# Kernel tail: last 512-column output chunk, residual, final RMS norm and stores split by token tile

A Trainium2 kernel in raw Bass, reviewed for correctness before it was run.

## The reference

~~~python
import jax, jax.numpy as jnp
from jax import lax
import numpy as np
D_MODEL = 2048
BATCH = 1
SEQ = 256
DEPTH = 1
CHUNK = 64
EPS = 1e-6
POOL_WIDTH = 1024
POOL_WINDOWS = (2, 4, 8, 16)
N_POOL_GROUPS = 4
POOL_GROUP = POOL_WIDTH // N_POOL_GROUPS
N_Q_HEADS = 16
N_KV_HEADS = 4
HEAD_DIM = 64
ATTN_WIDTH = N_Q_HEADS * HEAD_DIM
KV_WIDTH = N_KV_HEADS * HEAD_DIM
WINDOW = 128
WINDOW_CHUNKS = WINDOW // CHUNK
CONV_WIDTH = 1024
CONV_KERNEL = 31
N_BRANCHES = 3
IN_SPLITS = (POOL_WIDTH, POOL_WIDTH, ATTN_WIDTH, KV_WIDTH, KV_WIDTH, ATTN_WIDTH,
             CONV_WIDTH, CONV_WIDTH, CONV_WIDTH, N_BRANCHES * D_MODEL)
IN_WIDTH = 2 * POOL_WIDTH + 2 * ATTN_WIDTH + 2 * KV_WIDTH + 3 * CONV_WIDTH + N_BRANCHES * D_MODEL
kernel_name = "hybrid_pool_swa_conformer_parallel"
def rms_norm(x, g):
    xf = x.astype(jnp.float32)
    y = xf * lax.rsqrt(jnp.mean(xf * xf, axis=-1, keepdims=True) + EPS)
    return y.astype(x.dtype) * g
def layer_norm(x, g, b):
    xf = x.astype(jnp.float32)
    mu = jnp.mean(xf, axis=-1, keepdims=True)
    var = jnp.mean(jnp.square(xf - mu), axis=-1, keepdims=True)
    return ((xf - mu) * lax.rsqrt(var + EPS)).astype(x.dtype) * g + b
def multiscale_pool(u, pool_w, pool_scale):
    B, S, _ = u.shape
    ug = u.astype(jnp.float32).reshape(B, S, N_POOL_GROUPS, POOL_GROUP)
    cs = jnp.cumsum(ug, axis=1)
    t = jnp.arange(S)
    means = []
    for gi, w in enumerate(POOL_WINDOWS):
        c_g = cs[:, :, gi]
        prev = jnp.pad(c_g, ((0, 0), (w, 0), (0, 0)))[:, :S]
        cnt = jnp.minimum(t + 1, w).astype(jnp.float32)[None, :, None]
        means.append((c_g - prev) / cnt)
    mixed = (jnp.stack(means, axis=2) - ug).astype(u.dtype)
    y = jnp.einsum('bsgc,gcd->bsgd', mixed, pool_w)
    return y.reshape(B, S, POOL_WIDTH) * pool_scale
def window_attention(q, k, v, sink):
    B, S = q.shape[:2]
    nc = S // CHUNK
    grp = N_Q_HEADS // N_KV_HEADS
    qc = q.reshape(B, nc, CHUNK, N_KV_HEADS, grp, HEAD_DIM)
    pad = WINDOW_CHUNKS * CHUNK
    def band(t):
        tp = jnp.pad(t, ((0, 0), (pad, 0), (0, 0), (0, 0)))
        tp = tp.reshape(B, nc + WINDOW_CHUNKS, CHUNK, N_KV_HEADS, HEAD_DIM)
        return jnp.concatenate([tp[:, i:i + nc] for i in range(WINDOW_CHUNKS + 1)], axis=2)
    kb, vb = band(k), band(v)
    s = jnp.einsum('bnqhgd,bnkhd->bnhgqk', qc, kb).astype(jnp.float32) * (HEAD_DIM ** -0.5)
    n_keys = (WINDOW_CHUNKS + 1) * CHUNK
    key_chunk = jnp.arange(nc)[:, None] - WINDOW_CHUNKS + jnp.arange(n_keys)[None, :] // CHUNK
    valid = (key_chunk >= 0)[None, :, None, None, None, :]
    s = jnp.where(valid, s, -jnp.inf)
    sk = sink.astype(jnp.float32).reshape(1, 1, N_KV_HEADS, grp, 1, 1)
    m = jnp.maximum(jnp.max(s, axis=-1, keepdims=True), sk)
    p = jnp.exp(s - m)
    denom = jnp.sum(p, axis=-1, keepdims=True) + jnp.exp(sk - m)
    p = (p / denom).astype(v.dtype)
    o = jnp.einsum('bnhgqk,bnkhd->bnqhgd', p, vb)
    return o.reshape(B, S, ATTN_WIDTH)
def conformer_conv(a, b, dw, dw_b, ln_g, ln_b, pw):
    g = a * jax.nn.sigmoid(b)
    gp = jnp.pad(g, ((0, 0), (CONV_KERNEL - 1, 0), (0, 0)))
    y = lax.conv_general_dilated(gp, dw[:, None, :], window_strides=(1,), padding='VALID',
                                 dimension_numbers=('NWC', 'WIO', 'NWC'),
                                 feature_group_count=CONV_WIDTH) + dw_b
    y = jax.nn.silu(layer_norm(y, ln_g, ln_b))
    return y @ pw
def setup_inputs(seed: int = 0) -> dict:
    key = jax.random.key(seed)
    ks = jax.random.split(key, 20)
    f32 = jnp.float32
    def nrm(k, shape, scale):
        return jax.random.normal(k, shape, f32) * scale
    L, D = DEPTH, D_MODEL
    return {
        "x": nrm(ks[0], (BATCH, SEQ, D), 1.0),
        "c": nrm(ks[1], (BATCH, D), 1.0),
        "norm_g": 1.0 + nrm(ks[2], (L, D), 0.05),
        "w_ada": nrm(ks[3], (L, D, 3 * D), 0.5 * D ** -0.5),
        "b_ada": nrm(ks[4], (L, 3 * D), 0.01),
        "w_in": nrm(ks[5], (L, D, IN_WIDTH), D ** -0.5),
        "pool_w": nrm(ks[6], (L, N_POOL_GROUPS, POOL_GROUP, POOL_GROUP), POOL_GROUP ** -0.5),
        "pool_scale": 1.0 + nrm(ks[7], (L, POOL_WIDTH), 0.1),
        "attn_sink": nrm(ks[8], (L, N_Q_HEADS), 1.0),
        "conv_dw": nrm(ks[9], (L, CONV_KERNEL, CONV_WIDTH), CONV_KERNEL ** -0.5),
        "conv_dw_b": nrm(ks[10], (L, CONV_WIDTH), 0.01),
        "conv_ln_g": 1.0 + nrm(ks[11], (L, CONV_WIDTH), 0.05),
        "conv_ln_b": nrm(ks[12], (L, CONV_WIDTH), 0.01),
        "conv_pw": nrm(ks[13], (L, CONV_WIDTH, CONV_WIDTH), CONV_WIDTH ** -0.5),
        "w_branch_pool": nrm(ks[14], (L, POOL_WIDTH, D), POOL_WIDTH ** -0.5),
        "w_branch_attn": nrm(ks[15], (L, ATTN_WIDTH, D), ATTN_WIDTH ** -0.5),
        "w_branch_conv": nrm(ks[16], (L, CONV_WIDTH, D), CONV_WIDTH ** -0.5),
        "w_out": nrm(ks[17], (L, D, D), D ** -0.5),
        "final_g": 1.0 + nrm(ks[18], (D,), 0.05),
    }
def reference(x, c, norm_g, w_ada, b_ada, w_in, pool_w, pool_scale, attn_sink, conv_dw, conv_dw_b,
              conv_ln_g, conv_ln_b, conv_pw, w_branch_pool, w_branch_attn, w_branch_conv, w_out,
              final_g):
    B, S, _ = x.shape
    split_idx = np.cumsum(IN_SPLITS)[:-1].tolist()
    c_act = jax.nn.silu(c)
    for l in range(DEPTH):
        mod = c_act @ w_ada[l] + b_ada[l]
        shift, scale, gate = jnp.split(mod, 3, axis=-1)
        h = rms_norm(x, norm_g[l]) * (1 + scale[:, None]) + shift[:, None]
        proj = h @ w_in[l]
        pool_u, pool_z, q, k, v, attn_z, conv_a, conv_b, conv_z, gates = jnp.split(proj, split_idx, axis=-1)
        y_pool = multiscale_pool(pool_u, pool_w[l], pool_scale[l]) * jax.nn.silu(pool_z)
        y_attn = window_attention(q.reshape(B, S, N_Q_HEADS, HEAD_DIM),
                                  k.reshape(B, S, N_KV_HEADS, HEAD_DIM),
                                  v.reshape(B, S, N_KV_HEADS, HEAD_DIM),
                                  attn_sink[l]) * jax.nn.silu(attn_z)
        y_conv = conformer_conv(conv_a, conv_b, conv_dw[l], conv_dw_b[l], conv_ln_g[l], conv_ln_b[l],
                                conv_pw[l]) * jax.nn.silu(conv_z)
        g_pool, g_attn, g_conv = jnp.split(jax.nn.sigmoid(gates), 3, axis=-1)
        merged = (g_pool * (y_pool @ w_branch_pool[l])
                  + g_attn * (y_attn @ w_branch_attn[l])
                  + g_conv * (y_conv @ w_branch_conv[l]))
        x = x + gate[:, None] * (merged @ w_out[l])
    return rms_norm(x, final_g)
_drawn_inputs = setup_inputs
def setup_inputs(seed=0):
    import zlib
    import numpy as np
    out = dict(_drawn_inputs(seed))
    spreads = {}
    factors = {'norm_g': 6.072,
     'b_ada': 8.0,
     'pool_scale': 5.814,
     'attn_sink': 8.0,
     'conv_dw_b': 64.0,
     'conv_ln_g': 49.522,
     'conv_ln_b': 200.0}
    for name, (base, spread) in spreads.items():
        noise = np.random.default_rng([zlib.crc32(name.encode()), seed]).standard_normal(out[name].shape)
        drawn = base * np.exp(spread * noise) if base else spread * noise
        out[name] = __import__('jax').numpy.asarray(drawn.astype(out[name].dtype))
    for name, factor in factors.items():
        out[name] = (out[name] * factor).astype(out[name].dtype)
    return out
~~~

## The kernel before

This version passed the check below.

Parts that the change does not touch are left out, as marked.

~~~python
import concourse.bass as bass
from concourse import mybir
from contextlib import ExitStack
P = 128
D_MODEL, SEQ = 2048, 256
TH = SEQ // P
KT = D_MODEL // P
COLS = 512
PK = 4
RING = 4
EPS = 1e-6
BRANCH = 1024
BT = BRANCH // P
TAPS = 31
HEADS, KV_HEADS, HEAD_DIM = 16, 4, 64
GROUP = HEADS // KV_HEADS
CHUNK = 64
WINDOWS = (2, 4, 8, 16)
PAD = 16
COL_POOL_U, COL_POOL_Z, COL_Q, COL_KV, COL_ATTN_Z = 0, 1024, 2048, 3072, 3584
COL_CONV_A, COL_CONV_B, COL_CONV_Z, COL_GATES = 4608, 5632, 6656, 7680
MASKED = -1e30
V_NORM_G, V_B_ADA, V_POOL_SCALE, V_DW_B, V_LN_G, V_LN_B, V_ROWS = 0, 16, 64, 72, 80, 88, 96
ADA0 = 32
OPENING = 12
M_CONV, M_POOL, M_KV, M_Q = 0, 16, 24, 28
M_Z, M_ATTN, M_PW, M_POOLB, M_CONVB, M_OUT, M_END = 36, 60, 84, 88, 112, 136, 152
N_ATTN, N_PW, N_POOLB, N_CONVB, N_OUT = 14, 22, 24, 32, 40
CHUNK_END = {0: 10, 1: 11}
CHUNK_END.update({n: 4 * n + 8 for n in range(2, N_ATTN)})
CHUNK_END.update({N_PW + j: M_PW + 2 * j + 2 for j in range(2)})
CHUNK_END.update({N_OUT + j: M_OUT + 4 * j + 4 for j in range(4)})
OPEN = []
for _q in range(4):
    for _i in range(RING):
        if _q and _i == RING - 1:
            OPEN += [("weights", _q - 1, 0)]
        OPEN += [("shift", _q, _i), ("scale", _q, _i)]
    if _q:
        OPEN += [("weights", _q - 1, 1), ("weights", _q - 1, 2)]
OPEN += [("weights", 3, _c) for _c in range(3)]
SHIFTS = 16
def opening_places(kind):
    return [g for g, piece in enumerate(OPEN) if piece[0] == kind]
def freeing(g):
    if g < len(OPEN) and OPEN[g][0] == "shift":
        return "PE", opening_places("shift").index(g) + 1
    if g < len(OPEN):
        return "DVE", sum(piece[0] != "shift" for piece in OPEN[:g + 1])
    return "DVE", g + 1 - SHIFTS
TAP_STEP = 5
DVE_TILES = 6
def program(nc, a, out):
    F32 = mybir.dt.float32
    F32R = mybir.dt.float32r
    ALU = mybir.AluOpType
    ACT = mybir.ActivationFunctionType
    AX = mybir.AxisListType.X
    HALF = D_MODEL // 2
    base = 16512
    KB = 1024
# ... lines 62 to 137 left out
    with ctx:
        def bank(name, shape):
            return ctx.enter_context(nc.psum_tensor(name, shape, F32))
        def sem(name):
            return ctx.enter_context(nc.semaphore(name))
# ... lines 143 to 165 left out
        a1_copied = sem("a1_copied")
        glu_ready, glu_t, glu_copied = sem("glu_ready"), sem("glu_transposed"), sem("glu_copied")
        conv_dve, conv_pool = sem("conv_dve"), sem("conv_pool")
        ln_partial = sem("ln_partial")
        ln_summed, ln_centered, ln_squared = sem("ln_summed"), sem("ln_centered"), sem("ln_squared")
        ln_sq_summed, ln_scaled, ln_silu = sem("ln_sq_summed"), sem("ln_scaled"), sem("ln_silu")
        ln_high, ln_ready = sem("ln_high"), sem("ln_ready")
        u_t, u_copied, mixed_ready = sem("u_transposed"), sem("u_copied"), sem("mixed_ready")
        pool_mm, pool_out, pool_z_used = sem("pool_mm"), sem("pool_out"), sem("pool_z_used")
        k_t, k_copied, q_t, q_copied = sem("k_transposed"), sem("k_copied"), sem("q_transposed"), sem("q_copied")
        scores_done, scores_read, max_ready = sem("scores_done"), sem("scores_read"), sem("max_ready")
        exp_done, denom_ready = sem("exp_done"), sem("denom_ready")
        probs_td, probs_copied = sem("probs_transposed"), sem("probs_copied")
        pv_done, attn_ready = sem("pv_done"), sem("attn_ready")
        y_t, y_high, y_ready = sem("y_transposed"), sem("y_high"), sem("y_ready")
        merged_ready = sem("merged_ready")
        gate_summed, gate_rows_mm, gate_added = sem("gate_summed"), sem("gate_rows_mm"), sem("gate_added")
        res_ready, res_squared, res_scaled = sem("res_ready"), sem("res_squared"), sem("res_scaled")
        rstd_ready, out_ready, out_high = sem("rstd_ready"), sem("out_ready"), sem("out_tile1_ready")
        block = ctx.enter_context(nc.Block())
        w_in = a["w_in"][0].rearrange("(k p) n -> p k n", p=P)
        w_ada = a["w_ada"][0].rearrange("(p k) n -> p k n", k=KT)
        w_pw = a["conv_pw"][0].rearrange("(k p) n -> p k n", p=P)
        w_out = a["w_out"][0].rearrange("(k p) n -> p k n", p=P)
        w_branch = [a[n][0].rearrange("(k p) n -> p k n", p=P)
                    for n in ("w_branch_pool", "w_branch_attn", "w_branch_conv")]
        x_rows = a["x"][0].rearrange("(h p) n -> p h n", p=P)
        out_rows = out[0].rearrange("(h p) n -> p h n", p=P)
        POOL_B, ATTN_B, CONV_B = 0, 1, 2
        def split_g(m):
            if m < OPENING:
                return opening_places("weights")[m]
            return m + ADA0 + (16 if m >= M_OUT else 0)
        def chunk_of(m):
            return m // 4 - 1
        def freed(n):
            return acc_free[n % 2], n // 2 + 1
        def x_side(b):
            return acc[b % 2][:, :, :].rearrange("p h (t s) -> p (h t) s", s=SEQ)
        ATTN_LOOP = (ATTN_B, M_ATTN, ADA0 + M_ATTN, 12, N_ATTN)
        POOL_LOOP = (POOL_B, M_POOLB, ADA0 + M_POOLB, 16, N_POOLB)
        CONV_LOOP = (CONV_B, M_CONVB, ADA0 + 8 + M_CONVB, 16, N_CONVB)
        @block.sync
        def _(sp):
            def load(w, k0, col, g, slot):
                if g >= RING:
                    who, count = freeing(g - RING)
                    sp.wait_ge(shift_done if who == "PE" else raw_done, count)
                sp.dma_start(raw[:, slot], w[:, k0:k0 + PK, col:col + COLS]).then_inc(loaded[slot], 16)
            def load_chunk(w, col, g, kt=KT):
                for i in range(kt // PK):
                    load(w, PK * i, col, g + i, (g + i) % RING)
            sp.dma_start(c_sig, a["c"][0].rearrange("(p k) -> p k", k=KT)).then_inc(c_loaded, 16)
            sp.dma_start(x_tok[:, :, :], x_rows).then_inc(x_loaded, 16)
            for g, (kind, q, i) in enumerate(OPEN):
                if kind == "weights":
# ... lines 222 to 238 left out
                        for i in range(4):
                            k = 6 * j + i
                            load(w_in, PK * i, it * (2 * COLS) + COL_GATES + D_MODEL * b + COLS * j,
                                 it * step + g0 + k, k % RING)
                        for i in range(2):
                            k = 6 * j + 4 + i
                            load(w_branch[b], PK * i, shift + COLS * j, it * step + g0 + k, k % RING)
                    if step == 16:
                        for i in range(4):
                            load(w_ada, PK * i, it * COLS + 2 * D_MODEL + (COLS * 2 if b == CONV_B else 0),
                                 it * step + g0 + 12 + i, i)
            branch_loads(ATTN_B, ADA0 + M_ATTN, 12)
            load_chunk(w_pw, 0, ADA0 + M_PW, BT)
            load_chunk(w_pw, COLS, ADA0 + M_PW + 2, BT)
            branch_loads(POOL_B, ADA0 + M_POOLB, 16)
            branch_loads(CONV_B, ADA0 + 8 + M_CONVB, 16)
            for j in range(4):
                load_chunk(w_out, COLS * j, ADA0 + 16 + M_OUT + 4 * j)
            sp.wait_ge(out_ready, 1)
            sp.dma_start(out_rows[:, 0, :], x_res[:, 0, :]).then_inc(stored, 16)
            sp.wait_ge(stored, 16 * TH)
        @block.gpsimd
        def _(pool):
            count = [0]
            def chained(ins):
                count[0] += 1
                ins.then_inc(pool_chain, 1)
                pool.wait_ge(pool_chain, count[0])
            chained(nc.gpsimd.memset(ident[:, :], 0.0))
            nc.gpsimd.affine_select(out=ident[:, :], in_=ident[:, :], compare_op=ALU.not_equal, fill=1.0,
                                    base=0, pattern=[[-1, P]], channel_multiplier=1).then_inc(ident_ready, 1)
            for row, name, rows in ((V_NORM_G, "norm_g", 16), (V_B_ADA, "b_ada", 48),
                                    (V_POOL_SCALE, "pool_scale", 8), (V_DW_B, "conv_dw_b", 8),
                                    (V_LN_G, "conv_ln_g", 8), (V_LN_B, "conv_ln_b", 8)):
                pool.dma_start(vec_rows[row:row + rows, :], a[name][0].rearrange("(r p) -> r p", p=P)
                               ).then_inc(vec_loaded, 16)
            tap_view = a["conv_dw"][0].rearrange("k (t c) -> (k t) c", c=P)
            for i in range(2):
                pool.dma_start(tap_rows[0:124, i, :], tap_view[124 * i:124 * (i + 1), :]).then_inc(tap_loaded, 16)
# ... lines 278 to 293 left out
            for i in range(2):
                pool.wait_ge(*(freed(0) if i == 0 else (a1_copied, 1)))
                pool.wait_ge(*freed(1 + i))
                nc.gpsimd.tensor_tensor(glu_a[i][:, :, :], glu_a[i][:, :, :], glu_b[:, :, :], ALU.mult
                                        ).then_inc(glu_ready, 1)
# ... lines 299 to 331 left out
            nc.gpsimd.tensor_tensor(conv_acc[:, tiles, :], conv_acc[:, tiles, :],
                                    wide(vec[:, V_DW_B + DVE_TILES:V_DW_B + BT]), ALU.add).then_inc(conv_pool, 1)
            pool.wait_ge(y_t, 4)
            pool.dma_start(gate_rows[:, :], a["b_ada"][0, 2 * D_MODEL:3 * D_MODEL].partition_broadcast(P)
                           ).then_inc(gate_b_loaded, 16)
            pool.wait_ge(used, M_CONVB)
            pool.dma_start(x_res[:, :, :], x_rows).then_inc(x_res_loaded, 16)
            pool.wait_ge(merged_ready, 8)
            pool.dma_start(final_rows[:, :], a["final_g"].partition_broadcast(P)).then_inc(final_loaded, 16)
        @block.scalar
        def _(act):
            def split(slot, raw_slot, full, free=None):
                act.wait_ge(loaded[raw_slot], full)
                if free is not None:
                    act.wait_ge(used, free)
                nc.scalar.activation(wh[:, slot], raw[:, raw_slot], ACT.Copy).then_inc(high_done, 1)
            def split_at(m):
                if m < M_END:
                    g = split_g(m)
                    split(m % RING, g % RING, 16 * (g // RING + 1), m - RING + 1 if m >= RING else None)
            def evacuate(n, dst, func):
                act.wait_ge(used, CHUNK_END[n])
                nc.scalar.activation(dst, acc[n % 2][:, :, :], func).then_inc(acc_free[n % 2], 1)
            def spread(dst, src, ready, count, signal):
                act.wait_ge(ready, count)
                nc.scalar.activation(dst, src, ACT.Copy).then_inc(signal, 1)
            act.wait_ge(c_loaded, 16)
            nc.scalar.activation(c_act, c_sig, ACT.Silu).then_inc(c_ready, 1)
            act.wait_ge(x_loaded, 16)
            for h in range(TH):
                if h:
                    act.wait_ge(x_squared, h)
                nc.scalar.activation(square_out[:, :], x_tok[:, h, :], ACT.Square,
                                     accum_out=x_sum[:, h:h + 1]).then_inc(x_squared, 1)
            act.wait_ge(var_ready, 1)
            nc.scalar.activation(x_rstd, x_var, ACT.Sqrt).then_inc(root_ready, 1)
            for b in range(4):
                spread(x_chan[:, 4 * b:4 * b + 4, :], x_side(b), x_t, b + 1, x_copied)
# ... lines 370 to 393 left out
            for m in range(OPENING - RING, M_ATTN):
# ... lines 395 to 425 left out
                if m in (31, 35):
# ... lines 427 to 430 left out
                    n = chunk_of(m)
                    act.wait_ge(used, CHUNK_END[n])
                    for h in range(TH):
                        last = nc.scalar.activation(
# ... lines 435 to 453 left out
                if 40 <= m <= 54 and m % 2 == 0:
# ... lines 455 to 457 left out
                    nc.scalar.activation(probs_t[:, :, :].rearrange("p k c -> p (k c)")[:, 0:width],
                                         pb[:, 0:width], ACT.Copy).then_inc(probs_copied, 1)
                if 38 <= m <= 52 and m % 2 == 0:
                    softmax_exp((m - 38) // 2)
                if m == 54:
                    act.wait_ge(ln_centered, 1)
                    act.wait_ge(pool_z_used, 2)
                    nc.scalar.activation(squares[:, :, :], conv_acc[:, :, :], ACT.Square).then_inc(ln_squared, 1)
                if m == 57:
                    act.wait_ge(var_ready, 2)
                    nc.scalar.activation(ln_rstd, ln_stat[:, :], ACT.Sqrt).then_inc(root_ready, 1)
                    act.wait_ge(ln_scaled, 1)
                    for t in range(BT):
# ... lines 471 to 474 left out
                if m == 59:
                    act.wait_ge(ln_silu, 1)
                    act.wait_ge(attn_ready, 8)
                    nc.scalar.activation(s0_h[:, :, :], squares[:, :, :], ACT.Copy).then_inc(ln_high, 1)
                if m in (56, 57):
                    b = m - 56
# ... lines 481 to 496 left out
            branch_loop(*ATTN_LOOP)
            for m in range(M_PW, M_POOLB):
                if m in (84, 85):
                    b = m - 84
                    act.wait_ge(y_t, 3 + b)
                    for t in range(4):
                        last = nc.scalar.activation(s1_h[:, 4 * b + t, :], (pa, pb)[b][:, bass.ts(t, SEQ)], ACT.Copy,
                                                    scale=vec[:, V_POOL_SCALE + 4 * b + t:V_POOL_SCALE + 4 * b + t + 1])
                    last.then_inc(y_high, 1)
                split_at(m + RING)
            branch_loop(*POOL_LOOP)
            for b in range(2):
                spread(s0_h[:, 4 * b:4 * b + 4, :], (pa, pb)[b][:, :].rearrange("p (t s) -> p t s", t=4),
                       y_t, 5 + b, y_high)
            branch_loop(*CONV_LOOP)
            for j in range(4):
                spread(act_h[:, 4 * j:4 * j + 4, :], (pa, pb)[j % 2][:, :].rearrange("p (t s) -> p t s", t=4),
                       y_t, 7 + j, y_high)
            def square_result(j):
                act.wait_ge(res_ready, j + 1)
                for h in range(TH):
                    if j or h:
                        act.wait_ge(res_squared, TH * j + h)
                    nc.scalar.activation(square_dump, x_res[:, h, bass.ts(j, COLS)], ACT.Square,
                                         accum_out=out_sums[:, 4 * h + j:4 * h + j + 1]).then_inc(res_squared, 1)
            nc.scalar.activation(out_rstd, x_var, ACT.Sqrt)
            for m in range(M_OUT, M_END):
                if m in (140, 144, 148):
                    square_result((m - 140) // 4)
                split_at(m + RING)
            square_result(3)
            act.wait_ge(var_ready, 3)
            nc.scalar.activation(out_rstd, out_sum, ACT.Sqrt).then_inc(root_ready, 1)
            act.wait_ge(rstd_ready, 1)
            nc.scalar.activation(x_res[:, 1, :], x_res[:, 1, :], ACT.Copy, scale=out_rstd[:, 1:2]).then_inc(out_high, 1)
            act.wait_ge(out_high, 1)
            act.dma_start(out_rows[:, 1, :], x_res[:, 1, :]).then_inc(stored, 16)
        @block.vector
        def _(dve):
            count = [0]
            def chained(ins):
                count[0] += 1
                ins.then_inc(dve_chain, 1)
                dve.wait_ge(dve_chain, count[0])
            def split(slot, raw_slot, highs):
                dve.wait_ge(high_done, highs)
                nc.vector.tensor_tensor(wl[:, slot], raw[:, raw_slot], wh[:, slot].bitcast(F32), ALU.subtract
                                        ).then_inc(raw_done, 1)
            def split_at(m):
                if m < M_END:
                    split(m % RING, split_g(m) % RING, m + 1)
            def low_halves(b, dst_h, dst_l, src):
                dve.wait_ge(y_high, b + 1)
                nc.vector.tensor_tensor(dst_l, src[:, :].rearrange("p (t s) -> p t s", t=4),
                                        dst_h.bitcast(F32), ALU.subtract).then_inc(y_ready, 1)
            def inverse_root(root, var, tmp, number):
                dve.wait_ge(root_ready, number)
                chained(nc.vector.reciprocal(root, root))
                chained(nc.vector.scalar_tensor_tensor(tmp, root, -0.5, root, ALU.mult, ALU.mult))
# ... lines 556 to 558 left out
            dve.wait_ge(x_squared, 2)
            nc.vector.tensor_scalar(x_var, x_sum, 1.0 / D_MODEL, EPS, ALU.mult, ALU.add).then_inc(var_ready, 1)
            dve.wait_ge(var_ready, 1)
            inverse_root(x_rstd, x_var, newton, 1)
            for h in range(TH):
# ... lines 564 to 574 left out
            for q in range(4):
                if q:
                    dve.wait_ge(mod_t, q)
                for i in range(RING):
# ... lines 579 to 582 left out
                    for t in range(PK):
# ... lines 584 to 589 left out
                        if t < PK - 1:
                            chained(last)
                    last.then_inc(raw_done, 1)
                    if q == 0 and i == 2:
                        vectors()
                    if i < RING - 1:
                        dve.wait_ge(raw_done, freeing(g)[1])
                if q:
                    dve.wait_ge(h_high, q)
# ... lines 599 to 627 left out
            def conv_tap(i):
# ... lines 629 to 638 left out
                else:
                    dve.wait_ge(conv_dve, i - 1)
                    ins = nc.vector.scalar_tensor_tensor(conv_acc[:, t, :], window, tap, conv_acc[:, t, :],
                                                         ALU.mult, ALU.add)
                ins.then_inc(conv_dve, 1)
            def score_max(u):
                width = P * (u % 2 + 1)
# ... lines 646 to 679 left out
            for m in range(OPENING - RING, M_ATTN):
# ... lines 681 to 713 left out
                if m == 55:
                    dve.wait_ge(ln_squared, 1)
                    nc.vector.tensor_reduce(ln_stat[:, :], squares[:, :, :].rearrange("p t s -> p s t"), AX,
                                            ALU.add).then_inc(ln_partial, 1)
                if m == 57:
                    dve.wait_ge(ln_sq_summed, 1)
                    nc.vector.tensor_scalar(ln_stat[:, :], pa[:, COLS:COLS + SEQ], 1.0 / BRANCH, EPS,
                                            ALU.mult, ALU.add).then_inc(var_ready, 1)
                    dve.wait_ge(var_ready, 2)
                    inverse_root(ln_rstd, ln_stat[:, :], ln_newton, 2)
                    nc.vector.tensor_tensor(conv_acc[:, :, :], conv_acc[:, :, :],
# ... lines 725 to 735 left out
            def branch_loop(b, m0, g0, step, n0):
                gate0 = 2 if b == CONV_B else 0
                with dve.Fori(0, 2) as it:
                    for k in range(12):
                        if step == 16 and k == 11:
                            dve.wait_ge(gate_rows_mm, it + (gate0 + 1))
                            dve.wait_ge(gate_b_loaded, 16)
                            row = gate_rows[:, bass.ds(it * COLS + COLS * gate0, COLS)]
                            nc.vector.tensor_tensor(row, row, pa[:, 0:COLS], ALU.add).then_inc(gate_added, 1)
                        if k in (5, 11):
                            n, j = n0 + 2 * (k // 6) + 1, k // 6
# ... lines 747 to 752 left out
                            else:
                                dve.wait_ge(raw_done, it * step + (g0 - SHIFTS + k + RING))
                                nc.vector.tensor_tensor(gated[:, :, :], acc[n % 2][:, :, :], gate_sig[:, :, :],
                                                        ALU.mult).then_inc(acc_free[n % 2], 1)
# ... lines 757 to 760 left out
                        if step == 16 and k == 7:
                            for i in range(RING):
                                dve.wait_ge(loaded[i], it * (4 * step) + 16 * ((g0 + 12) // RING + 1))
                                for t in range(PK):
# ... lines 765 to 768 left out
                                    else:
                                        if t:
                                            dve.wait_ge(gate_summed, it * 12 + (12 * gate0 + 3 * i + t))
                                        else:
                                            dve.wait_ge(raw_done, it * 16 + (g0 - SHIFTS + 12 + i))
                                        last = nc.vector.scalar_tensor_tensor(gate_sums[:, :], src, column,
                                                                              gate_sums[:, :], ALU.mult, ALU.add)
                                    last.then_inc(gate_summed if t < PK - 1 else raw_done, 1)
            branch_loop(*ATTN_LOOP)
            for m in range(M_PW, M_POOLB):
# ... lines 779 to 787 left out
                if m in (85, 87):
                    j = (m - 85) // 2
                    n = N_PW + j
                    half = zs_conv[:, :, bass.ts(j, COLS)]
                    dve.wait_ge(*freed(12 + j))
                    dve.wait_ge(used, CHUNK_END[n])
                    nc.vector.tensor_tensor(half, acc[n % 2][:, :, :], half, ALU.mult).then_inc(acc_free[n % 2], 1)
                split_at(m + RING)
            branch_loop(*POOL_LOOP)
# ... lines 797 to 802 left out
                low_halves(6 + j, act_h[:, tiles, :], act_l[:, tiles, :], (pa, pb)[j % 2])
            def residual(j):
                n = N_OUT + j
                cols = bass.ts(j, COLS)
                dve.wait_ge(used, CHUNK_END[n])
                if j:
                    dve.wait_ge(res_ready, j)
                nc.vector.tensor_tensor(out_tmp[:, :, :], acc[n % 2][:, :, :],
                                        gate_rows[:, cols].unsqueeze(1).broadcast_to([P, TH, COLS]), ALU.mult
                                        ).then_inc(acc_free[n % 2], 1)
                dve.wait_ge(*freed(n))
                nc.vector.tensor_tensor(x_res[:, :, cols], x_res[:, :, cols], out_tmp[:, :, :], ALU.add
                                        ).then_inc(res_ready, 1)
            def scale_result(j):
                cols = bass.ts(j, COLS)
                if j == 0:
                    dve.wait_ge(final_loaded, 16)
                dve.wait_ge(res_squared, TH * (j + 1))
                return nc.vector.tensor_tensor(x_res[:, :, cols], x_res[:, :, cols],
                                               final_rows[:, cols].unsqueeze(1).broadcast_to([P, TH, COLS]), ALU.mult)
            dve.wait_ge(gate_added, 4)
            dve.wait_ge(x_res_loaded, 16)
            for m in range(M_OUT, M_END):
                if m % 4 == 3:
                    residual((m - M_OUT) // 4)
                if m in (142, 146, 150):
                    scale_result((m - 142) // 4)
                split_at(m + RING)
            dve.wait_ge(res_squared, 4 * TH)
            chained(nc.vector.tensor_reduce(out_sum, out_sums.rearrange("p (h j) -> p h j", h=TH), AX, ALU.add))
            nc.vector.tensor_scalar(out_sum, out_sum, 1.0 / D_MODEL, EPS, ALU.mult, ALU.add).then_inc(var_ready, 1)
            chained(scale_result(3))
            dve.wait_ge(var_ready, 3)
            inverse_root(out_rstd, out_sum, newton, 3)
            nc.vector.engine_nop().then_inc(rstd_ready, 1)
            nc.vector.tensor_scalar(x_res[:, 0, :], x_res[:, 0, :], out_rstd[:, 0:1], None, ALU.mult
                                    ).then_inc(out_ready, 1)
        @block.tensor
        def _(pe):
            def piece(lhs_h, lhs_l, k0, slot, sums, count, first, last):
                pe.wait_ge(raw_done, count)
                for i in range(PK):
                    for h in range(TH):
                        tokens = slice(P * h, P * (h + 1))
                        begin, end = first and i == 0, last and i == PK - 1
                        xh, xl = lhs_h[:, k0 + i, tokens], lhs_l[:, k0 + i, tokens]
                        nc.tensor.matmul(sums[:, h, :], xh, wh[:, slot, i, :], start=begin, stop=False)
                        nc.tensor.matmul(sums[:, h, :], xh, wl[:, slot, i, :], start=False, stop=False)
                        ins = nc.tensor.matmul(sums[:, h, :], xl, wh[:, slot, i, :], start=False, stop=end)
                ins.then_inc(used, 1)
            def transpose4(dst, src, ready):
                for t in range(4):
                    for h in range(TH):
                        ins = nc.tensor.transpose(dst[:, SEQ * t + P * h:SEQ * t + P * (h + 1)],
                                                  src(h, t), ident[:, :])
                ins.then_inc(ready, 1)
            def block_of(buf, col=0):
                return lambda h, t: buf[:, h, col + P * t:col + P * (t + 1)]
            hidden = (act_h, act_l)
            slot0, slot1 = (s0_h, s0_l), (s1_h, s1_l)
            def shift_piece(q, i):
                g = OPEN.index(("shift", q, i))
                pe.wait_ge(loaded[g % RING], 16 * (g // RING + 1))
                if q and i == 0:
                    pe.wait_ge(shift_copied, q)
                for t in range(PK):
                    k = PK * i + t
                    ins = nc.tensor.matmul(pb[0:1, 0:COLS], c_act[:, k:k + 1], raw[:, g % RING, t, :],
                                           start=(k == 0), stop=(k == KT - 1))
                ins.then_inc(shift_done, 1)
            def modulation(q):
                if q:
                    pe.wait_ge(mod_ready, q)
                pe.wait_ge(shift_copied, q + 1)
                for t in range(PK):
                    nc.tensor.matmul(pb[:, COLS + 4 + t:COLS + 5 + t], shift_row[0:1, P * t:P * (t + 1)],
                                     ones[0:1, 0:1], start=True, stop=True)
                pe.wait_ge(raw_done, freeing(OPEN.index(("scale", q, RING - 1)))[1])
                for t in range(PK):
                    ins = nc.tensor.matmul(pb[:, COLS + t:COLS + t + 1], ada_sums[:, P * t:P * (t + 1)],
                                           ones[:, 0:1], start=True, stop=True)
                ins.then_inc(mod_t, 1)
            def opening(q, c):
                m = 3 * q + c
# ... lines 887 to 894 left out
            for b in range(4):
# ... lines 896 to 898 left out
                for t in range(4):
                    for h in range(TH):
                        ins = nc.tensor.transpose(dst[:, t, P * h:P * (h + 1)],
                                                  x_tok[:, h, COLS * b + P * t:COLS * b + P * (t + 1)], ident[:, :])
                ins.then_inc(x_t, 1)
            shift_piece(0, 1)
            pe.wait_ge(vec_loaded, 16 * 6)
            pe.wait_ge(tap_loaded, 16 * 2)
            nc.tensor.transpose(pa[:, 0:V_ROWS], vec_rows[0:V_ROWS, :], ident[0:V_ROWS, 0:V_ROWS])
            nc.tensor.transpose(pa[:, 128:252], tap_rows[0:124, 0, :], ident[0:124, 0:124])
            nc.tensor.transpose(pa[:, 384:508], tap_rows[0:124, 1, :], ident[0:124, 0:124]).then_inc(vec_t, 1)
            shift_piece(0, 2)
            shift_piece(0, 3)
# ... lines 912 to 927 left out
            for q in (2, 3):
                for c in range(3):
                    opening(q, c)
            def stream(m, lhs, k0, n, first, last):
                if first:
                    pe.wait_ge(acc_free[n % 2], n // 2)
                piece(*lhs, k0, m % RING, acc[n % 2], freeing(split_g(m))[1], first, last)
            def unit_scores(u):
# ... lines 936 to 942 left out
                for g in range(GROUP):
                    ins = nc.tensor.matmul(pa[:, g * width:(g + 1) * width],
                                           q_chan[rows, hkv // 2, g, P * h:P * (h + 1)],
                                           k_chan[rows, hkv // 2, 0:width], start=True, stop=True)
                ins.then_inc(scores_done, 1)
            def unit_transpose(u):
                h = u % 2
# ... lines 950 to 953 left out
                for kt in range(h + 1):
                    for g in range(GROUP):
                        ins = nc.tensor.transpose(pb[:, COLS * kt + P * g:COLS * kt + P * (g + 1)],
                                                  probs[:, g * width + P * kt:g * width + P * (kt + 1)], ident[:, :])
                ins.then_inc(probs_td, 1)
            def unit_values(u):
                hkv, h = u // 2, u % 2
# ... lines 961 to 967 left out
            def column_sums(dst, ready):
                nc.tensor.matmul(dst, ones[:, :], ln_stat[:, :], start=True, stop=True).then_inc(ready, 1)
            for m in range(OPENING, M_ATTN):
                n = chunk_of(m)
# ... lines 972 to 980 left out
                if m in (21, 25):
                    i = (m - 21) // 4
                    pe.wait_ge(*freed(3 + i))
                    pe.wait_ge(glu_copied, i + 1)
                    transpose4((pb, pa)[i], block_of(u_tok), u_t)
                if m in (27, 32):
# ... lines 987 to 992 left out
                    for h in range(TH):
                        for gg in range(2):
                            g = 2 * i + gg
                            for k in range(2):
                                lo = PAD + P * h
                                ins = nc.tensor.matmul(pa[:, COLS * h + SEQ * gg:COLS * h + SEQ * (gg + 1)],
                                                       pool_in[:, 2 * g + k, lo:lo + P], pool_w[:, g, k, :],
                                                       start=(k == 0), stop=(k == 1))
                    ins.then_inc(pool_mm, 1)
                if m == 29:
                    pe.wait_ge(*freed(5))
                    pe.wait_ge(u_copied, 1)
                    for t in range(2):
                        for h in range(TH):
                            ins = nc.tensor.transpose(pb[:, SEQ * t + P * h:SEQ * t + P * (h + 1)],
                                                      kv_tok[:, h, P * t:P * (t + 1)], ident[:, :])
                    ins.then_inc(k_t, 1)
                if m in (33, 37):
                    i = (m - 33) // 4
                    pe.wait_ge(*freed(6 + i))
                    if i:
                        pe.wait_ge(pool_out, 2)
# ... lines 1015 to 1030 left out
                if m in (56, 57):
                    b = m - 56
                    pe.wait_ge(attn_ready, 8)
                    if b:
                        pe.wait_ge(var_ready, 2)
                    transpose4((pb, pa)[b], block_of(zs_attn, COLS * b), y_t)
            def branch_loop(b, m0, g0, step, n0, lhs, ready):
                with pe.Fori(0, 2) as it:
                    for k in range(12):
                        if k == 4:
                            pe.wait_ge(y_ready, ready)
                        n = n0 + 2 * (k // 6) + (k % 6 >= 4)
                        first, last = k % 6 in (0, 4), k % 6 in (3, 5)
# ... lines 1044 to 1047 left out
                        if step == 16 and k == 10:
                            pe.wait_ge(raw_done, it * 16 + (g0 - SHIFTS + 16))
                            nc.tensor.matmul(pa[:, 0:COLS], ones[:, :], gate_sums[:, :], start=True, stop=True
                                             ).then_inc(gate_rows_mm, 1)
# ... lines 1052 to 1062 left out
            branch_loop(*POOL_LOOP, slot1, 4)
            for b in range(2):
                pe.wait_ge(*freed(N_PW + b))
                if b == 0:
                    pe.wait_ge(gate_added, 2)
                else:
                    pe.wait_ge(y_ready, 4)
                transpose4((pa, pb)[b], block_of(zs_conv, COLS * b), y_t)
            branch_loop(*CONV_LOOP, slot0, 6)
            def merged_by_channels(j):
                pe.wait_ge(merged_ready, 8 if j == 3 else 7 if j == 2 else 6)
                if j == 0:
                    pe.wait_ge(gate_added, 4)
                else:
                    pe.wait_ge(y_ready, 5 + j)
                transpose4((pa, pb)[j % 2], block_of(merged, COLS * j), y_t)
            merged_by_channels(0)
            merged_by_channels(1)
            for m in range(M_OUT, M_END):
                j, i = (m - M_OUT) // 4, (m - M_OUT) % 4
                if j == 0:
                    pe.wait_ge(y_ready, 7 + i)
                stream(m, hidden, PK * i, N_OUT + j, i == 0, i == 3)
                if m in (M_OUT, M_OUT + 1):
                    merged_by_channels(2 + m - M_OUT)
_INPUTS = ["x", "c", "norm_g", "w_ada", "b_ada", "w_in", "pool_w", "pool_scale", "attn_sink", "conv_dw",
           "conv_dw_b", "conv_ln_g", "conv_ln_b", "conv_pw", "w_branch_pool", "w_branch_attn",
           "w_branch_conv", "w_out", "final_g"]
def kernel(**inputs):
    import numpy as np
    import concourse.bacc as bacc
    from concourse.bass_utils import run_bass_kernel_spmd as run
    nc = bacc.Bacc("TRN2", target_bir_lowering=False, num_devices=1)
    arrays, args = {}, {}
    for name in _INPUTS:
        array = np.ascontiguousarray(inputs[name])
        arrays[f"in_{name}"] = array
        args[name] = nc.dram_tensor(f"in_{name}", array.shape, mybir.dt.from_np(array.dtype),
                                    kind="ExternalInput").ap()
    out = nc.dram_tensor("out", (1, SEQ, D_MODEL), mybir.dt.float32, kind="ExternalOutput").ap()
    program(nc, args, out)
    result = run(nc, [arrays], core_ids=[0])
    return result.results[0]["out"]
~~~

## The change

The last column chunk of the output projection used to be summed for both 128-token tiles together, so the final norm and the stores started only after every matmul. The change sums tile 0 over all four K pieces, signals `tile_summed`, then sums tile 1, so that tile 0's residual, square sum, inverse root and store run under tile 1's matmuls. Each tile's final scaling is divided by columns: VectorE scales the low half for a store from SP, and ScalarE scales the high half and stores it from its own queue.

~~~diff
--- before.py
+++ after.py
@@ -28,9 +28,9 @@
 N_ATTN, N_PW, N_POOLB, N_CONVB, N_OUT = 14, 22, 24, 32, 40
 CHUNK_END = {0: 10, 1: 11}
 CHUNK_END.update({n: 4 * n + 8 for n in range(2, N_ATTN)})
 CHUNK_END.update({N_PW + j: M_PW + 2 * j + 2 for j in range(2)})
-CHUNK_END.update({N_OUT + j: M_OUT + 4 * j + 4 for j in range(4)})
+CHUNK_END.update({N_OUT + j: M_OUT + 4 * j + 4 for j in range(3)})
 OPEN = []
 for _q in range(4):
     for _i in range(RING):
         if _q and _i == RING - 1:
@@ -180,9 +180,10 @@
         y_t, y_high, y_ready = sem("y_transposed"), sem("y_high"), sem("y_ready")
         merged_ready = sem("merged_ready")
         gate_summed, gate_rows_mm, gate_added = sem("gate_summed"), sem("gate_rows_mm"), sem("gate_added")
         res_ready, res_squared, res_scaled = sem("res_ready"), sem("res_squared"), sem("res_scaled")
-        rstd_ready, out_ready, out_high = sem("rstd_ready"), sem("out_ready"), sem("out_tile1_ready")
+        tile_summed, rstd_ready = sem("tile_summed"), sem("rstd_ready")
+        out_ready, out_high = sem("out_ready"), sem("out_high_half_ready")
         block = ctx.enter_context(nc.Block())
         w_in = a["w_in"][0].rearrange("(k p) n -> p k n", p=P)
         w_ada = a["w_ada"][0].rearrange("(p k) n -> p k n", k=KT)
         w_pw = a["conv_pw"][0].rearrange("(k p) n -> p k n", p=P)
@@ -253,11 +254,12 @@
             branch_loads(POOL_B, ADA0 + M_POOLB, 16)
             branch_loads(CONV_B, ADA0 + 8 + M_CONVB, 16)
             for j in range(4):
                 load_chunk(w_out, COLS * j, ADA0 + 16 + M_OUT + 4 * j)
-            sp.wait_ge(out_ready, 1)
-            sp.dma_start(out_rows[:, 0, :], x_res[:, 0, :]).then_inc(stored, 16)
-            sp.wait_ge(stored, 16 * TH)
+            for h in range(TH):
+                sp.wait_ge(out_ready, h + 1)
+                sp.dma_start(out_rows[:, h, 0:HALF], x_res[:, h, 0:HALF]).then_inc(stored, 16)
+            sp.wait_ge(stored, 16 * 2 * TH)
         @block.gpsimd
         def _(pool):
             count = [0]
             def chained(ins):
@@ -511,27 +513,30 @@
             branch_loop(*CONV_LOOP)
             for j in range(4):
                 spread(act_h[:, 4 * j:4 * j + 4, :], (pa, pb)[j % 2][:, :].rearrange("p (t s) -> p t s", t=4),
                        y_t, 7 + j, y_high)
-            def square_result(j):
-                act.wait_ge(res_ready, j + 1)
-                for h in range(TH):
-                    if j or h:
-                        act.wait_ge(res_squared, TH * j + h)
-                    nc.scalar.activation(square_dump, x_res[:, h, bass.ts(j, COLS)], ACT.Square,
-                                         accum_out=out_sums[:, 4 * h + j:4 * h + j + 1]).then_inc(res_squared, 1)
+            def square_result(j, h, ready):
+                act.wait_ge(res_ready, ready)
+                if j or h:
+                    act.wait_ge(res_squared, TH * j + h)
+                nc.scalar.activation(square_dump, x_res[:, h, bass.ts(j, COLS)], ACT.Square,
+                                     accum_out=out_sums[:, 4 * h + j:4 * h + j + 1]).then_inc(res_squared, 1)
             nc.scalar.activation(out_rstd, x_var, ACT.Sqrt)
             for m in range(M_OUT, M_END):
                 if m in (140, 144, 148):
-                    square_result((m - 140) // 4)
+                    j = (m - 140) // 4
+                    for h in range(TH):
+                        square_result(j, h, j + 1)
                 split_at(m + RING)
-            square_result(3)
-            act.wait_ge(var_ready, 3)
-            nc.scalar.activation(out_rstd, out_sum, ACT.Sqrt).then_inc(root_ready, 1)
-            act.wait_ge(rstd_ready, 1)
-            nc.scalar.activation(x_res[:, 1, :], x_res[:, 1, :], ACT.Copy, scale=out_rstd[:, 1:2]).then_inc(out_high, 1)
-            act.wait_ge(out_high, 1)
-            act.dma_start(out_rows[:, 1, :], x_res[:, 1, :]).then_inc(stored, 16)
+            for h in range(TH):
+                square_result(3, h, 4 + h)
+                act.wait_ge(var_ready, 3 + h)
+                nc.scalar.activation(out_rstd[:, h:h + 1], out_sum[:, h:h + 1], ACT.Sqrt).then_inc(root_ready, 1)
+                act.wait_ge(rstd_ready, h + 1)
+                half = x_res[:, h, HALF:D_MODEL]
+                nc.scalar.activation(half, half, ACT.Copy, scale=out_rstd[:, h:h + 1]).then_inc(out_high, 1)
+                act.wait_ge(out_high, h + 1)
+                act.dma_start(out_rows[:, h, HALF:D_MODEL], half).then_inc(stored, 16)
         @block.vector
         def _(dve):
             count = [0]
             def chained(ins):
@@ -817,27 +822,35 @@
                 cols = bass.ts(j, COLS)
                 if j == 0:
                     dve.wait_ge(final_loaded, 16)
                 dve.wait_ge(res_squared, TH * (j + 1))
-                return nc.vector.tensor_tensor(x_res[:, :, cols], x_res[:, :, cols],
-                                               final_rows[:, cols].unsqueeze(1).broadcast_to([P, TH, COLS]), ALU.mult)
+                nc.vector.tensor_tensor(x_res[:, :, cols], x_res[:, :, cols],
+                                        final_rows[:, cols].unsqueeze(1).broadcast_to([P, TH, COLS]), ALU.mult)
             dve.wait_ge(gate_added, 4)
             dve.wait_ge(x_res_loaded, 16)
             for m in range(M_OUT, M_END):
-                if m % 4 == 3:
+                if m in (139, 143, 147):
                     residual((m - M_OUT) // 4)
                 if m in (142, 146, 150):
                     scale_result((m - 142) // 4)
                 split_at(m + RING)
-            dve.wait_ge(res_squared, 4 * TH)
-            chained(nc.vector.tensor_reduce(out_sum, out_sums.rearrange("p (h j) -> p h j", h=TH), AX, ALU.add))
-            nc.vector.tensor_scalar(out_sum, out_sum, 1.0 / D_MODEL, EPS, ALU.mult, ALU.add).then_inc(var_ready, 1)
-            chained(scale_result(3))
-            dve.wait_ge(var_ready, 3)
-            inverse_root(out_rstd, out_sum, newton, 3)
-            nc.vector.engine_nop().then_inc(rstd_ready, 1)
-            nc.vector.tensor_scalar(x_res[:, 0, :], x_res[:, 0, :], out_rstd[:, 0:1], None, ALU.mult
-                                    ).then_inc(out_ready, 1)
+            cols = slice(3 * COLS, D_MODEL)
+            for h in range(TH):
+                rest = x_res[:, h, cols]
+                dve.wait_ge(tile_summed, h + 1)
+                chained(nc.vector.tensor_tensor(out_tmp[:, h, :], acc[(N_OUT + 3) % 2][:, h, :], gate_rows[:, cols],
+                                                ALU.mult))
+                nc.vector.tensor_tensor(rest, rest, out_tmp[:, h, :], ALU.add).then_inc(res_ready, 1)
+                dve.wait_ge(res_squared, 3 * TH + h + 1)
+                total = out_sum[:, h:h + 1]
+                chained(nc.vector.tensor_reduce(total, out_sums[:, 4 * h:4 * h + 4], AX, ALU.add))
+                nc.vector.tensor_scalar(total, total, 1.0 / D_MODEL, EPS, ALU.mult, ALU.add).then_inc(var_ready, 1)
+                chained(nc.vector.tensor_tensor(rest, rest, final_rows[:, cols], ALU.mult))
+                dve.wait_ge(var_ready, 3 + h)
+                inverse_root(out_rstd[:, h:h + 1], total, newton[:, h:h + 1], 3 + h)
+                nc.vector.engine_nop().then_inc(rstd_ready, 1)
+                half = x_res[:, h, 0:HALF]
+                nc.vector.tensor_scalar(half, half, out_rstd[:, h:h + 1], None, ALU.mult).then_inc(out_ready, 1)
         @block.tensor
         def _(pe):
             def piece(lhs_h, lhs_l, k0, slot, sums, count, first, last):
                 pe.wait_ge(raw_done, count)
@@ -849,8 +862,17 @@
                         nc.tensor.matmul(sums[:, h, :], xh, wh[:, slot, i, :], start=begin, stop=False)
                         nc.tensor.matmul(sums[:, h, :], xh, wl[:, slot, i, :], start=False, stop=False)
                         ins = nc.tensor.matmul(sums[:, h, :], xl, wh[:, slot, i, :], start=False, stop=end)
                 ins.then_inc(used, 1)
+            def half_piece(lhs_h, lhs_l, k0, slot, sums, h, first, last):
+                for i in range(PK):
+                    tokens = slice(P * h, P * (h + 1))
+                    begin, end = first and i == 0, last and i == PK - 1
+                    xh, xl = lhs_h[:, k0 + i, tokens], lhs_l[:, k0 + i, tokens]
+                    nc.tensor.matmul(sums[:, h, :], xh, wh[:, slot, i, :], start=begin, stop=False)
+                    nc.tensor.matmul(sums[:, h, :], xh, wl[:, slot, i, :], start=False, stop=False)
+                    ins = nc.tensor.matmul(sums[:, h, :], xl, wh[:, slot, i, :], start=False, stop=end)
+                return ins
             def transpose4(dst, src, ready):
                 for t in range(4):
                     for h in range(TH):
                         ins = nc.tensor.transpose(dst[:, SEQ * t + P * h:SEQ * t + P * (h + 1)],
@@ -1077,15 +1099,23 @@
                     pe.wait_ge(y_ready, 5 + j)
                 transpose4((pa, pb)[j % 2], block_of(merged, COLS * j), y_t)
             merged_by_channels(0)
             merged_by_channels(1)
-            for m in range(M_OUT, M_END):
+            for m in range(M_OUT, M_END - RING):
                 j, i = (m - M_OUT) // 4, (m - M_OUT) % 4
                 if j == 0:
                     pe.wait_ge(y_ready, 7 + i)
                 stream(m, hidden, PK * i, N_OUT + j, i == 0, i == 3)
                 if m in (M_OUT, M_OUT + 1):
                     merged_by_channels(2 + m - M_OUT)
+            pe.wait_ge(*freed(N_OUT + 1))
+            for h in range(TH):
+                for i in range(RING):
+                    m = M_END - RING + i
+                    if h == 0:
+                        pe.wait_ge(raw_done, freeing(split_g(m))[1])
+                    ins = half_piece(*hidden, PK * i, m % RING, acc[(N_OUT + 3) % 2], h, i == 0, i == RING - 1)
+                ins.then_inc(tile_summed, 1)
 _INPUTS = ["x", "c", "norm_g", "w_ada", "b_ada", "w_in", "pool_w", "pool_scale", "attn_sink", "conv_dw",
            "conv_dw_b", "conv_ln_g", "conv_ln_b", "conv_pw", "w_branch_pool", "w_branch_attn",
            "w_branch_conv", "w_out", "final_g"]
 def kernel(**inputs):
~~~

## The check

The check is the build for the chip, then a run in the instruction-level simulator with its race detector on. The run must end, and the outputs must be finite and agree with the reference within bounds. The ways it can end:

A. it passes
B. a data race: two accesses to the same memory (SBUF, PSUM or DRAM) that nothing orders, a PSUM bank conflict among them
C. a semaphore race: a wait that different increments can meet, or an increment or clear that is not ordered with a wait and can change what the wait sees
D. deadlock or hang: instructions wait on each other for ever, whether the build finds the cycle, the simulator stops, or the run times out
E. NaN or inf turns up in an output or on the way
F. wrong values: finite, but they differ from the reference by more than the check allows
G. a read of memory that was never written or still holds another tile's data, or an access out of bounds
H. the build refuses the kernel: no space, an operand or instruction that the hardware rules do not allow, or a check of the builder such as low-precision accumulation
I. the chip stops the program with an error

## The review, before the run

**PE weights and `used`.** The new tail no longer increments `used`, so it stops at 148. The largest remaining waits are `split_at(151)`, which asks for 151-4+1 = 148, and `CHUNK_END[42]` = 136+8+4 = 148. The entry for chunk 43 is removed, and `residual` is called only for 0, 1 and 2 (m = 139, 143, 147). Nothing waits for 149 or more.

Pieces 148 to 151 sit in slots 0 to 3. The waits are `raw_done` >= `freeing(split_g(m))[1]` = 181 to 184, the same counts that `stream` used. Tile 1 rereads the four slots, and `split_at` does nothing for m >= 152, so no one overwrites them.

**PSUM.** `freed(N_OUT + 1)` is `acc_free[1]` >= 21, equal to the old `n // 2` for n = 43. `acc[1][:, h, :]` is 512 fp32 words, one bank per tile. VectorE reads bank h=0 while PE writes bank h=1. `start` falls on i=0 and `stop` on i=3 within each bank, so neither group clears the other's bits. The last matmul of each tile carries the `tile_summed` increment.

**`out_tmp` reuse, the place that deserves the least trust.** The old `residual(3)` had `dve.wait_ge(res_ready, 3)` before overwriting `out_tmp`; the new loop has no such line. The order still exists. `scale_result(2)` at m=150 waits `res_squared` >= 6, and ScalarE produces 5 and 6 only after `square_result(2, h, 3)` has waited `res_ready` >= 3. That increment comes from the add that reads `out_tmp`. The write-after-read is ordered through ScalarE.

**Semaphore counts, h = 0 / 1.**
- `res_ready` becomes 4 / 5; ScalarE waits `4 + h`.
- `res_squared` becomes 7 / 8; VectorE waits `3 * TH + h + 1` = 7 / 8, and ScalarE's own wait is 6 / 7.
- `var_ready` 3 / 4, `root_ready` 3 / 4 and `rstd_ready` 1 / 2 all match their waits.
- `out_high` and `out_ready` are 1 / 2 and match.
- `stored` gets four DMAs of 16, and SP waits `16 * 2 * TH` = 64, the full total, so no partial count can satisfy it.

**Deadlock.** For each tile the sequence is PE, VectorE add, ScalarE square, VectorE reduce, ScalarE root, VectorE Newton, ScalarE copy. PE waits on nothing from this tail. ScalarE enters h=1 only after its h=0 copy, and VectorE's h=1 add does not wait on that copy. No cycle exists.

**`x_res`.** The `rest` multiply by `final_rows` waits for that tile's square. ScalarE's high half covers chunks 2 and 3. Their scaling precedes the `engine_nop` that signals `rstd_ready`, with chained waits between, the same pattern as before. Low and high halves are disjoint, and so are the tiles. Each DMA reads its half after that half's scaling signals, and nothing writes it later.

**Small operands.** `out_sum`, `newton` and `out_rstd` were used as [P, 2]; the column slices are [P, 1]. The reduce takes [P, 4] to [P, 1]. Accesses to different columns are also ordered by `root_ready` and `out_high`. `out_sum` is now written while PE still runs, and its allocation is not shown; an alias with a PE operand seems unlikely. `square_dump` and `out_tmp` already ran under the stream in chunks 0 to 2.

**Numerics.** The products and the K order within each bank are unchanged, as are the square sums and Newton step. Only the engine doing some of the last multiplies differs. All squares precede the `final_rows` multiply of the same columns.

**Build.** There is one more semaphore, and all operands start at partition 0. The float32r matmuls have the same form as `piece`.

Chances: A 91%, B 4%, C 1%, D 1%, E 0.5%, F 1%, G 0.5%, H 1%, I 0%.

Forecast: A

## The result

The version passed the check.

## Which parts matter

Each of these was run through the same check:

- the change without its part at lines 515 to 533 (from `def square_result(j):`) of the kernel before: read memory that it had not written, or went out of bounds ("RuntimeError: Attempt to read data for sbuf tensor small_103 (id: 60) accessed memory that's partially uninitialized")

## Why

The version passed, and the one ablation run shows one part of the new tail that cannot be left out.

**The two ends of the norm handshake.** VectorE now fills the norm's small operands one column at a time. `tensor_reduce(total, out_sums[:, 4 * h:4 * h + 4], AX, ALU.add)` writes only `out_sum[:, h:h + 1]`, and `var_ready` rises after each column. ScalarE reads to match: `act.wait_ge(var_ready, 3 + h)`, then a `Sqrt` of `out_sum[:, h:h + 1]`.

The run that kept ScalarE's old lines failed on a "partially uninitialized" read of an SBUF tensor named `small_103`. By the code, the old ScalarE waits `var_ready` at 3 and then takes the root of all of `out_sum`. At that count VectorE has written column 0 only. It cannot go on to column 1 before `root_ready` reaches 3, which that very `Sqrt` must raise. So the unwritten read does not depend on timing. The declaration of `small_103` is not printed, so identifying it with `out_sum` is an inference.

The same mixed version has a second fault. The old `square_result(3)` waits `res_ready` for 4 and then squares both tiles, while tile 1's residual is signalled only at 5. The new `square_result(3, h, 4 + h)` closes this. By the code it is a read of old values rather than a race, since VectorE reaches tile 1's add only after `root_ready` 3. The run stopped on the unwritten read, so it shows nothing about this fault.

**`used` stops at 148.** The last four pieces signal `tile_summed` instead. The largest waits left are `split_at(151)`, which asks for 148, and `CHUNK_END[42]`, also 148. A `residual(3)` left in the loop would have looked up a `CHUNK_END` entry that no longer exists (not run).

**Weights read twice.** Tile 1 goes through the four slots again. `split_at` is guarded by `if m < M_END`, so nothing refills them. The `raw_done` waits at h = 0, 181 to 184, cover both passes.

**PSUM.** PE enters `acc[1]` after `pe.wait_ge(*freed(N_OUT + 1))`, which is 21, as `stream` would have asked. Each `acc[1][:, h, :]` is 512 fp32, the size of one bank. VectorE can therefore read tile 0 while PE sums tile 1, with `start` and `stop` set per tile. Signalling before the i = 3 piece of a tile would have exposed a partial sum (not run).

**`out_tmp`.** The direct wait on `res_ready` is gone for the last chunk. `scale_result(2)` waits `res_squared` for 6, which ScalarE reaches only after `res_ready` 3, signalled by the add that last read `out_tmp`. Dropping that scale from before the new loop would have removed this link (not run). By the code a second one remains if a later VectorE increment covers earlier VectorE work: `tile_summed` 1 follows PE's wait for `raw_done` 184, which VectorE's `split_at(151)` raises after `residual(2)`.

**Stores.** Four DMAs add 16 each to `stored`, and SP waits `16 * 2 * TH` = 64. The old total of 32 could have let SP pass before all four stores had landed (not run).

Only the ScalarE part was taken out in a run. The other places rest on reading plus the pass. No timing is shown, so whether the tail got shorter is open.

## On a chip

The high-half copy on ScalarE rests on the chained waits ahead of `nc.vector.engine_nop().then_inc(rstd_ready, 1)`, which hold that signal until the earlier VectorE work has ended; no chip run of this pattern is shown. The overlap of VectorE's read of tile 0 with PE's writes of tile 1 needs the two halves of `acc[1]` to lie in different banks, because the skill's PSUM page says a same-bank, same-quadrant overlap raises a hardware error and is not stalled. The allocation line for `acc` is not printed, so that point rests on the shape in the code and the simulator pass.

## The review in hindsight

The forecast was right. The deciding step was the count table per tile, `res_ready` 4 / 5, `var_ready` 3 / 4 and `root_ready` 3 / 4, set against waits that move with `h`. The ablation run failed once ScalarE stopped following that per-tile order.

The `out_tmp` paragraph was also sound: it noticed the missing direct wait and found a replacement through `res_squared` 6. It was a reasonable place to distrust, though the run shown says nothing about it.

One point is left unsaid under "Small operands". It checks shapes and ordering between columns, which was right, but does not state that column 1 of `out_sum` is unwritten when `var_ready` first reaches 3. ScalarE's narrowed `Sqrt` operand is therefore needed for correctness, not just for overlap. The VectorE loop writing `total = out_sum[:, h:h + 1]` shows it.

## What to carry to other kernels

When a producer is changed to fill a shared operand slice by slice, check that every consumer's operand lies within the slices its semaphore count covers. A consumer still reading the full width at the first count can read parts not yet written, as the run with the old ScalarE code did. Recount each semaphore per slice on both engines, and when a direct wait disappears, check whether another chain still orders the buffer's reuse.
